# A change to a kernel

A Trainium2 kernel in raw Bass. Each change is traced through the code before it is run; then its result is given, and at the end why.

## The inputs

From the reference program:

~~~python
D_MODEL = 1024
BATCH = 1
SEQ = 256
DEPTH = 1
CHUNK = 64
D_MIX = D_MODEL
ATTN_HEADS = 8
ATTN_KV_HEADS = 2
HEAD_DIM = 64
ATTN_GROUP = ATTN_HEADS // ATTN_KV_HEADS
WINDOW = 128
WIN_CHUNKS = WINDOW // CHUNK
BAND = (WIN_CHUNKS + 1) * CHUNK
D_ATTN = ATTN_HEADS * HEAD_DIM
D_KV = ATTN_KV_HEADS * HEAD_DIM
POOL_WINDOWS = (2, 4, 8, 16)
POOL_GROUPS = len(POOL_WINDOWS)
D_POOL = D_MIX - D_ATTN
POOL_GROUP_DIM = D_POOL // POOL_GROUPS
D_IN = D_ATTN + 2 * D_KV + D_POOL
REL_BUCKETS = 32
REL_MAX_DIST = 128
PEER_KEYS = 128
PEER_EXPERTS = PEER_KEYS * PEER_KEYS
PEER_HEADS = 8
PEER_TOPK = 16
PEER_QDIM = 256
PEER_HALF = PEER_QDIM // 2
PEER_TOKEN_BLOCK = 128
EPS = 1e-6
NEG_INF = -1e30
N_HEADS = 8
HEAD_DIM_2 = D_MODEL // N_HEADS
ATTN_WIDTH = N_HEADS * HEAD_DIM_2
ROT_DIM = HEAD_DIM_2 // 4
ROPE_THETA = 500000.0
MOBA_BLOCK = 256
MOBA_TOPK = 3
Q_CHUNK = 32
LRU_WIDTH = D_MODEL
LRU_BLOCKS = 4
LRU_BLOCK_WIDTH = LRU_WIDTH // LRU_BLOCKS
CONV_WIDTH = 4
LRU_C = 8.0
def setup_inputs(seed=0):
    out = dict(first_inputs(seed))
    for name, value in second_inputs(seed + 1).items():
        if name != "x":
            out[name + "_2"] = value
    return out
def setup_inputs(seed=0):
    import zlib
    import numpy as np
    out = dict(_drawn_inputs(seed))
    spreads = {}
    factors = {'norm1_g': 3.441,
     'q_norm_g': 8.0,
     'k_norm_g': 8.0,
     'attn_sinks': 8.0,
     'pool_scale': 11.863,
     'norm2_g': 56.696,
     'b_rg_a_2': 64.0,
     'b_rg_i_2': 64.0,
     'rel_bias': 3.382,
     'attn_pre_norm_2': 6.232,
     'attn_post_norm_2': 32.027,
     'conv_b_2': 43.223,
     'mlp_pre_norm_2': 28.8,
     'mlp_post_norm_2': 33.855}
    for name, (base, spread) in spreads.items():
        noise = np.random.default_rng([zlib.crc32(name.encode()), seed]).standard_normal(out[name].shape)
        drawn = base * np.exp(spread * noise) if base else spread * noise
        out[name] = jnp.asarray(drawn.astype(out[name].dtype))
    for name, factor in factors.items():
        out[name] = (out[name] * factor).astype(out[name].dtype)
    return out
~~~

## The kernel

This version passes the check below. Parts that the changes do not touch are left out, as marked.

~~~python
import itertools
import math
from contextlib import ExitStack
import numpy as np
import concourse.bass as bass
from concourse import mybir
F32 = mybir.dt.float32
F32R = mybir.dt.float32r
U32 = mybir.dt.uint32
ALU = mybir.AluOpType
ACT = mybir.ActivationFunctionType
AX = mybir.AxisListType.X
P = 128
SEQ = 256
NT = SEQ // P
D = 1024
NC_ = D // P
EPS = 1e-6
NEG = -1e30
FLT_LOW = -3.0e38
HEADS = 8
# ... lines 22 to 31 left out
SLOTS = NT * TOPK
# ... lines 33 to 50 left out
W_BA, W_BL, W_OUT2, W_MLP, W_END = 90, 98, 106, 114, 178
F_P, F_PQ, F_X2, F_QK2, F_RG, F_G2, F_GATES = 0, 2, 18, 26, 42, 58, 66
F_BA, F_BL, F_UP = 82, 90, 98
C_N1, C_PS, C_AP, C_CW, C_CB, C_BA, C_BI, C_LAM, C_MP, C_QG, C_N2, C_END = 0, 8, 12, 20, 52, 60, 68, 76, 84, 92, 94, 102
def bc(ap, axis, n):
    a = ap.unsqueeze(axis)
    shape = list(a.shape)
    shape[axis] = n
    return a.broadcast_to(shape)
def topk_at(h, t):
    return (2 * h + t if h < 2 else h + 2) * TOPK_STAGES
def gates_at(h, t):
    return 2 * h + t + 1 if h < 2 else h + 3
# ... lines 64 to 80 stand in the diff
        def sb(name, shape, dt=F32):
            return ctx.enter_context(nc.sbuf_tensor(name, shape, dt))
        def sem(name):
            return ctx.enter_context(nc.semaphore(name))
        ps = ctx.enter_context(nc.psum_tensor("ps", [P, 8, 512], F32))
        def banks(b, n=1):
            return ps[:, b:b + n, :].rearrange("p b n -> p (b n)")
        ring = sb("ring", [P, RING, 1024])
        x = sb("x", [P, NT, D])
        xn = sb("xn", [P, NT, D])
        w_hl = sb("w_hl", [P, SPLIT, 2, NC_, P], F32R)
        extra_hl = sb("extra_hl", [P, 2, NC_, P], F32R)
        xT = sb("xT", [P, 2, NC_, SEQ], F32R)
# ... lines 94 to 96 left out
        late_hl = sb("late_hl", [P, 2, 2, NC_, P], F32R)
        yT = sb("yT", [P, 2, NC_, SEQ], F32R)
        with nc.sbuf_tensor("arena2", [P, 6144], F32) as arena2:
            pass
        pq_hl = sb("pq_hl", [P, 2, 2, NC_, P], F32R)
        sb("arena2_upper", [P, 2048])
        bias = sb("bias", [P, HEADS, SEQ])
        causal = sb("causal", [P, SEQ])
        prob = sb("prob", [P, 3072])
        row_gain = sb("row_gain", [P, D])
        ident = sb("ident", [P, P])
        cols = sb("cols", [P, C_END])
        sinks = sb("sinks", [P, HEADS])
        rel_sb = sb("rel_sb", [32, HEADS])
        iota16 = sb("iota16", [P, TOPK])
        ssq = sb("ssq", [P, NT])
        part_ssq = sb("part_ssq", [P, NT])
# ... lines 114 to 119 stand in the diff
        rinv = sb("rinv", [P, NT])
        qk_ss = sb("qk_ss", [P, 2 * 10])
        qk_root = sb("qk_root", [P, 2 * 10])
        qk_inv = sb("qk_inv", [P, 2, 10])
        mx = sb("mx", [P, NT, HEADS])
        negm = sb("negm", [P, NT, HEADS])
        den = sb("den", [P, NT, HEADS])
# ... lines 127 to 131 left out
        def view(buf, at, *dims):
            n = math.prod(dims)
# ... lines 134 to 147 left out
        uv_ring = view(arena, 0, GRING, 2 * D)
# ... lines 149 to 154 left out
        v2 = xn
# ... lines 156 to 160 left out
        rope_cos = bias[0:ROT, 0, :]
        rope_sin = bias[0:ROT, 1, :]
# ... lines 163 to 166 left out
        def prob_group(b, g):
# ... lines 168 to 173 left out
            return bias[:, 2 * g - 8:2 * g - 6, :].rearrange("p a b -> p (a b)")
        bias_flat = bias[:].rearrange("p h k -> p (h k)")
# ... lines 176 to 199 left out
        x_ld = [sem(f"x_ld{t}") for t in range(NT)]
        cols_ld, sinks_ld, pool_ld, row_ld, cst_ld, subk_ld = map(
            sem, ("cols_ld", "sinks_ld", "pool_ld", "row_ld", "cst_ld", "subk_ld"))
        rel_st, bias_ld, out_st = map(sem, ("rel_st", "bias_ld", "out_st"))
        w_ready = [sem(f"w_ready{i}") for i in range(RING)]
        w_used, w_hi, w_lo, rgw_ld = map(sem, ("w_used", "w_hi", "w_lo", "rgw_ld"))
        const_ready = sem("const_ready")
# ... lines 207 to 212 stand in the diff
        qksq_done, v1_done, qkms, qkroot, qkinv_s, qn_done = map(
            sem, ("qksq_done", "v1_done", "qkms", "qkroot", "qkinv_s", "qn_done"))
        rg_done, proj_evac, gated_evac = map(sem, ("rg_done", "proj_evac", "gated_evac"))
        qkT_done, qkT_evac = sem("qkT_done"), sem("qkT_evac")
        pool_mm, q_pool_done, band_mm, pool_evac, pool_lo = map(
            sem, ("pool_mm", "q_pool_done", "band_mm", "pool_evac", "pool_lo"))
        q0_mm, q0_rows, q0_turned, q0_evac = map(sem, ("q0_mm", "q0_rows", "q0_turned", "q0_evac"))
        sc0_done, sc0_evac, half_sq = map(sem, ("sc0_done", "sc0_evac", "half_sq"))
        s_done, s_evac, mx_step, negm_done, exp_done, den_step, p_done = map(
            sem, ("s_done", "s_evac", "mx_step", "negm_done", "exp_done", "den_step", "p_done"))
        pT_done, pT_evac, pv_done, aT_done, aT_lo = map(
            sem, ("pT_done", "pT_evac", "pv_done", "aT_done", "aT_lo"))
        mix_added = sem("mix_added")
        spx, spa = sem("spx"), sem("spa")
        sc_done, sc_evac = sem("sc_done"), sem("sc_evac")
        tk, half_decoded, first_index = sem("tk"), sem("half_decoded"), sem("first_index")
        ex_done, gates_done = sem("ex_done"), sem("gates_done")
        uv_ready = [sem(f"uv_ready{i}") for i in range(GRING)]
        dots_done, gel_done, w_done, diag_made, v_used = map(
            sem, ("dots_done", "gel_done", "w_done", "diag_made", "v_used"))
        x2_done = sem("x2_done")
        last_diag = sem("last_diag")
        v2_act, v2_dve = sem("v2_act"), sem("v2_dve")
        swap_ld = [sem(f"swap_ld{n}") for n in range(2)]
        rope_step, rope_done, g_evac = map(sem, ("rope_step", "rope_done", "g_evac"))
        conv_step, a_done, th_done, lru_step, sqrt_done, hl_done, hid_sq = map(
            sem, ("conv_step", "a_done", "th_done", "lru_step", "sqrt_done", "hl_done", "hid_sq"))
        hl_hi, hl_lo, hid_hi = sem("hl_hi"), sem("hl_lo"), sem("hid_hi")
# ... lines 241 to 247 stand in the diff
        sink_top, row_top, esink = (lambda t: small(0, t)), (lambda t: small(1, t)), (lambda t: small(2, t))
        def turn_bank(b, g):
            return 4 + g % 2 if b else (0, 1, 2, 3, 6, 7)[g]
        def split_pair(n):
            if n in (W_P + 2, W_P + 3):
                return pq_hl[:, n - W_P - 2]
# ... lines 254 to 257 left out
            if n in (W_OUT + 2, W_PQ + 2) or n >= W_MLP and (n - W_MLP) % 16 == 0:
                return extra_hl
            if n >= W_MLP and (n - W_MLP) % 16 == 1:
# ... lines 261 to 276 left out
        passed = {nc.gpsimd.engine: sem("passed_pool"), nc.vector.engine: sem("passed_dve")}
        block = ctx.enter_context(nc.Block())
        @block.sync
        def _(sp_):
            for t in range(NT):
                sp_.dma_start(x[:, t, :], A["x"][:, t, :]).then_inc(x_ld[t], 16)
            for n in range(RING):
                sp_.dma_start(ring[:, n, :], A["weights"][n]).then_inc(w_ready[n], 16)
            def next_weight(n):
                sp_.wait_ge(w_lo, n - RING + 1)
                sp_.dma_start(ring[:, n % RING, :], A["weights"][n]).then_inc(w_ready[n % RING], 16)
            sp_.dma_start(sinks[:], A["sinks"].broadcast_to([P, HEADS])).then_inc(sinks_ld, 16)
            sp_.wait_ge(rel_cp, 1)
            sp_.dma_start(rel_dram, rel_tab[0:HEADS, :]).then_inc(rel_st, 16)
            for n in range(RING, W_X2):
                next_weight(n)
                if n == 10:
                    sp_.dma_start(pool_w[:], A["pool_w"]).then_inc(pool_ld, 16)
                    sp_.dma_start(band[:], A["band"]).then_inc(pool_ld, 16)
                if n == 12:
                    sp_.dma_start(row_gain[:], A["norm2_g"].broadcast_to([P, D])).then_inc(row_ld, 16)
                if n == 14:
                    sp_.dma_start(subk[:], A["subkeys"]).then_inc(subk_ld, 16)
            last = PH * SLOTS - 1
            sp_.wait_ge(uv_ready[last % GRING], 16 * (last // GRING + 1))
            with sp_.Fori(0, (W_END - W_X2) // RING) as j:
                for s in range(RING):
                    n = W_X2 + s
                    sp_.wait_ge(w_lo, j * RING + (n - RING + 1))
                    sp_.dma_start(ring[:, n % RING, :], A["weights"][j * RING + n]).then_inc(w_ready[n % RING], 16)
        @block.gpsimd
        def _(pool):
# ... lines 309 to 311 left out
            pool.memset(eps_col[:], EPS).then_inc(spare_set, 1)
# ... lines 313 to 329 left out
            def gather(h, c):
# ... lines 331 to 333 left out
                pool.indirect_dma_start(uv_slot(n), None, A["peer_uv"],
                                        bass.IndirectOffsetOnAxis(idx_all[:, h, c:c + 1], 0))\
                    .then_inc(uv_ready[n % GRING], 16)
            for h in range(PH):
                for c in range(SLOTS):
# ... lines 339 to 342 left out
                    elif h < 2 and (c == TOPK or c == (h == 0)):
                        pool.wait_ge(half_decoded, 9 * (2 * h + c // TOPK + 1))
                    elif h < 2 and c % (TOPK // 2) == 0:
                        pool.wait_ge(tk, topk_at(h, c // TOPK) + TOPK_STAGES)
                    elif c == 0:
# ... lines 348 to 358 left out
            with pool.Fori(0, (W_MLP - W_X2) // 8 - 1) as i:
                for n in range(W_X2 + 8, W_X2 + 16):
                    split_lo(n, i)
            with pool.Fori(0, (W_END - W_MLP) // 16) as i:
                for n in range(W_MLP, W_MLP + 16):
                    split_lo(n, i, 16)
        @block.scalar
        def _(act):
            act.dma_start(cols[:], A["cols"]).then_inc(cols_ld, 16)
            act.dma_start(onehot[:], A["onehot"]).then_inc(cst_ld, 16)
            act.dma_start(rel_sb[:], A["rel_bias"]).then_inc(cst_ld, 16)
            def square_sum(t, src):
                act.activation(xn[:, t, :], src, ACT.Square, accum_out=ssq[:, t:t + 1]).then_inc(sq_done, 1)
            tables = itertools.count()
            def load_table(func):
# ... lines 374 to 376 left out
                act.activation(root_spare[:], eps_col[:], func).then_inc(table_asked, 1)
            def load_root_table():
                load_table(ACT.Sqrt)
            def square_root(r, t):
                act.wait_ge(sq_done, norm_at(r, t) + 1)
                eps = eps_col[:]
                if r == 1:
                    act.wait_ge(half_sq, 2 * t + 2)
                    eps = half_eps[:, t:t + 1]
                if (r, t) in PARTS:
                    act.wait_ge(part_sq, part_at(r, t) + 2)
                    eps = part_eps[:, t:t + 1]
                act.activation(root[:, t:t + 1], ssq[:, t:t + 1], ACT.Sqrt, bias=eps,
                               scale=1.0 / D).then_inc(root_done, 1)
# ... lines 391 to 397 stand in the diff
            def split_hi(n, i=None, step=8):
                def at(value, scale):
                    return value if i is None else i * scale + value
                act.wait_ge(w_ready[n % RING], at(16 * (n // RING + 1), step // RING * 16))
                if n >= SPLIT and n not in OWN_HOME:
                    act.wait_ge(w_used, at(PRIOR.get(n, n - SPLIT) + 1, step))
                act.activation(split_pair(n)[:, 0], raw(n), ACT.Identity).then_inc(w_hi, 1)
            def evac_xT(k, t, gain, chunks=range(NC_)):
                for c in chunks:
                    if c % 4 == 0:
                        act.wait_ge(tr_done, 4 * k + 2 * t + c // 4 + 1)
                    i = act.activation(xT[:, 0, c, t * P:(t + 1) * P],
                                       tr_banks(k, t)[:, c * P:(c + 1) * P], ACT.Identity,
                                       scale=1.0 if gain is None else cols[:, gain + c:gain + c + 1])
                    if c % 4 == 3:
                        i.then_inc(xT_act, 1)
            def evac_proj(f, dst, func=ACT.Identity, bias=0.0):
                return act.activation(dst, banks(f % 2)[:, 0:SEQ], func, bias=bias)
# ... lines 416 to 419 left out
            square_root(0, 0)
            act.wait_ge(cols_ld, 16)
            split_hi(0)
            square_root(0, 1)
            evac_xT(0, 0, C_N1)
            split_hi(1)
            evac_xT(0, 1, C_N1, range(0, 4))
            split_hi(2)
            evac_xT(0, 1, C_N1, range(4, NC_))
            act.wait_ge(rel_st, 16)
            act.dma_start(bias[:], bass.AP(tensor=rel_dram.tensor, offset=1,
# ... lines 431 to 436 left out
            for t in range(NT):
                act.activation(qk_sq[:, t, 0:512], banks(4 + t), ACT.Square).then_inc(qksq_done, 1)
                act.activation(qk_sq[:, t, 512:640], banks(6 + t)[:, 0:P], ACT.Square).then_inc(qksq_done, 1)
# ... lines 440 to 445 left out
            act.activation(qk_root[:], qk_ss[:], ACT.Sqrt, bias=eps_col[:], scale=1.0 / HD).then_inc(qkroot, 1)
            act.wait_ge(spx, 2)
            act.activation(sp[:, 1, :], sp[:, 0, :], ACT.Exp).then_inc(spa, 1)
            def pool_features(g):
                act.wait_ge(w_used, W_P + g + 1)
                evac_proj(F_P + g, pp[:, g, :]).then_inc(proj_evac, 1)
            act.wait_ge(qkT_done, 1)
            act.activation(qT[:, 0].rearrange("p a b -> p (a b)"), banks(2), ACT.Identity,
                           scale=cols[:, C_QG:C_QG + 1]).then_inc(qkT_evac, 1)
            act.wait_ge(qkT_done, 2)
            act.activation(kT[:], banks(3)[:, 0:SEQ], ACT.Identity,
                           scale=cols[:, C_QG + 1:C_QG + 2]).then_inc(qkT_evac, 1)
# ... lines 458 to 462 left out
            act.activation(qT[:, 1].rearrange("p a b -> p (a b)"), banks(4), ACT.Identity,
                           scale=cols[:, C_QG:C_QG + 1]).then_inc(qkT_evac, 1)
# ... lines 465 to 469 left out
            def exponentials(b, t, midway=None):
                act.wait_ge(negm_done, 2 * b + t + 1)
                for h in range(HEADS):
# ... lines 473 to 475 left out
                    i = act.activation(to, prob_view(t)[:, h, :], ACT.Exp,
                                       bias=negm[:, t, h:h + 1], accum_out=den[:, t, h:h + 1])
# ... lines 478 to 484 left out
            def heads_out(t, kv):
                n = 2 * t + kv
                act.wait_ge(pv_done, n + 1)
                src = banks(n).rearrange("p (c r n) -> p c r n", c=2, r=2)
                for r in range(2):
                    rows = slice(r * HD, (r + 1) * HD)
                    i = act.activation(yT[rows, 0, 2 * kv:2 * kv + 2, t * P:(t + 1) * P], src[rows, :, r, :],
                                       ACT.Identity)
# ... lines 493 to 496 left out
            def pooled_out(t):
                act.wait_ge(band_mm, t + 1)
                for g in range(4):
                    act.activation(yT[:, 0, 4 + g, t * P:(t + 1) * P], banks(1 if t else 6)[:, g * P:(g + 1) * P], ACT.Identity,
                                   scale=cols[:, C_PS + g:C_PS + g + 1]).then_inc(pool_evac, 1)
# ... lines 502 to 514 left out
            def mix_first_square(t):
                act.wait_ge(mix_added, 2 * t + 1)
                act.activation(xn[:, t, 0:512], x[:, t, 0:512], ACT.Square,
                               accum_out=half_ssq[:, t:t + 1]).then_inc(half_sq, 1)
                act.wait_ge(half_sq, 2 * t + 1)
                act.activation(half_eps[:, t:t + 1], half_ssq[:, t:t + 1], ACT.Identity, bias=eps_col[:],
                               scale=1.0 / D).then_inc(half_sq, 1)
            def mix_second_square(t):
                act.wait_ge(mix_added, 2 * t + 2)
                act.activation(xn[:, t, 512:D], x[:, t, 512:D], ACT.Square,
                               accum_out=ssq[:, t:t + 1]).then_inc(sq_done, 1)
                square_root(1, t)
            mix_first_square(0)
            evac_xT(1, 0, C_N2)
            mix_second_square(0)
            pool_rows_out(1)
            def query(m):
                act.wait_ge(w_used, W_PQ + m + 1)
                act.activation(qpT[:, m // 2 % 2, m % 2, :], banks((F_PQ + m) % 2)[:, 0:SEQ],
                               ACT.Identity).then_inc(proj_evac, 1)
# ... lines 535 to 547 left out
            def scores_out(hh):
                act.wait_ge(sc_done, hh)
                act.activation(sc_all[:, hh, :], banks(6 + hh % 2), ACT.Identity).then_inc(sc_evac, 1)
            def gate_exps(h, tiles=range(NT)):
# ... lines 552 to 555 left out
                for t in tiles:
                    act.activation(ex[:, h % 2, t, :], best[:, t, :], ACT.Exp, bias=nbest[:, t:t + 1],
                                   scale=rinv[:, t:t + 1], accum_out=exs[:, h % 2, t:t + 1]).then_inc(ex_done, 1)
            def x2_square(t):
                if t == 0:
                    act.wait_ge(v_used, PH * SLOTS - TOPK)
                    act.activation(xn[:, 0, :], banks(2, 2), ACT.Square, accum_out=ssq[:, 0:1]).then_inc(sq_done, 1)
                else:
                    act.wait_ge(first_half_done, 1)
                    first_half_square(2, 1, banks(4))
                    act.wait_ge(v_used, PH * SLOTS)
                    second_half_square(1, banks(5))
            def weights(n, count, turn):
# ... lines 569 to 574 left out
                act.wait_ge(gel_done, turn)
                for m in range(n, n + count):
                    act.activation(wts[:, turn_cols(m, 1)], gel[:, turn_cols(m, 1)], ACT.Identity,
                                   scale=gates[:, h % 2, m % SLOTS:m % SLOTS + 1]).then_inc(w_done, 1)
                for m in range(n, n + count):
# ... lines 580 to 582 left out
                    act.activation(diag[:, m % GRING, :], ident[:], ACT.Identity,
                                   scale=wts[:, turn_cols(m, 1)]).then_inc(diag_made, 1)
            def pair_weights(h, p):
# ... lines 586 to 590 left out
                if n == PH * SLOTS - LAST:
                    evac_xT(2, 0, C_AP, range(4, 8))
# ... lines 593 to 604 left out
            evac_xT(1, 1, C_N2)
# ... lines 606 to 620 left out
            for h in range(PH):
                for p in range(SLOTS // 2):
# ... lines 623 to 648 left out
                    if h == PH - 1 and p == 0:
                        act.wait_ge(tk, topk_at(PH - 1, 0) + TOPK_STAGES)
                        act.dma_start(rope_cos, A["rope_cos"]).then_inc(cst_ld, 16)
                        act.dma_start(rope_sin, A["rope_sin"]).then_inc(cst_ld, 16)
                    if h == PH - 1 and p == 10:
                        x2_square(0)
                        square_root(2, 0)
                    if h == PH - 1 and p == 13:
                        evac_xT(2, 0, C_AP, range(4))
            load_root_table()
            x2_square(1)
            square_root(2, 1)
            split_hi(W_X2)
            evac_xT(2, 1, C_AP)
            for n in range(W_X2 + 1, W_X2 + AHEAD):
                split_hi(n)
            for m in range(8):
                split_hi(W_X2 + m + AHEAD)
                act.wait_ge(w_used, W_X2 + m + 1)
                act.activation(xc[:, m, :], banks((F_X2 + m) % 2)[:, 0:SEQ], ACT.Identity,
                               scale=cols[:, C_CW + 24 + m:C_CW + 25 + m],
                               bias=cols[:, C_CB + m:C_CB + m + 1]).then_inc(proj_evac, 1)
# ... lines 671 to 674 left out
            def swap_rows(n):
                act.wait_ge(proj_evac, F_QK2 + 8 * n + 8)
                for lo in range(2):
                    swap_half(n, lo)
            for m in range(16):
                split_hi(W_QK2 + m + AHEAD)
                if m == 0:
                    act.dma_start(rg_w, A["rg_weights"]).then_inc(rgw_ld, 16)
                if m == 4:
                    act.dma_start(row_gain[:], A["attn_post"].broadcast_to([P, D])).then_inc(row_ld, 16)
# ... lines 685 to 689 left out
                evac_proj(F_QK2 + m, projT[:, m, :]).then_inc(proj_evac, 1)
            act.wait_ge(proj_evac, F_QK2 + 16)
            for f in range(16):
                dst, col = (Rg, C_BA) if f < 8 else (Ig, C_BI)
                act.wait_ge(rg_done, f + 1)
                evac_proj(F_RG + f, dst[:, f % 8, :], ACT.Sigmoid,
                          cols[:, col + f % 8:col + f % 8 + 1]).then_inc(proj_evac, 1)
# ... lines 697 to 699 left out
            act.wait_ge(proj_evac, F_RG + 16)
            act.wait_ge(rope_done, 1)
            for c in range(8):
                act.activation(a_buf[:, c, :], Rg[:, c, :], ACT.Exp, scale=s8[:, c:c + 1]).then_inc(a_done, 1)
                if c % 4 == 3:
                    split_hi(W_G2 + AHEAD + 1 + c // 4)
            for c in range(8):
                act.wait_ge(a_done, c + 1)
                act.activation(Rg[:, c, :], Rg[:, c, :], ACT.Tanh, scale=s8n[:, c:c + 1]).then_inc(th_done, 1)
# ... lines 709 to 718 left out
            act.activation(projT[:, 24:32, :], projT[:, 24:32, :], ACT.Gelu_apprx_tanh).then_inc(proj_evac, 8)
# ... lines 720 to 724 left out
            def gate_evacs(ms):
                for m in ms:
                    split_hi(W_GATES + m + AHEAD)
                    act.wait_ge(w_used, W_GATES + m + 1)
                    evac_proj(F_GATES + m, projT[:, 32 + m, :], ACT.Sigmoid).then_inc(proj_evac, 1)
            gate_evacs(range(5))
            for turn in range(3):
                evac_probT(1, range(2 * turn, 2 * turn + 2))
                gate_evacs(range(5 + turn, 6 + turn))
# ... lines 734 to 736 left out
            for n, b in enumerate((2, 3, 6, 7)):
                act.wait_ge(pv_done, 4 + n + 1)
                act.activation(yT[:, 0, 2 * n:2 * n + 2, :].rearrange("p a b -> p (a b)"), banks(b),
                               ACT.Identity).then_inc(aT_done, 1)
# ... lines 741 to 743 left out
            act.wait_ge(w_used, W_GATES + 16)
            for m in range(8):
                act.activation(xT[:, 0, m, :], xc[:, m, :], ACT.Identity).then_inc(hl_hi, 1)
                split_hi(W_BA + AHEAD + 1 + m)
            for n in range(W_BA + AHEAD + 9, W_MLP + 2):
                split_hi(n)
# ... lines 750 to 780 stand in the diff
                        split_hi(W_MLP + m + AHEAD, i, 16)
                    elif W_MLP + 16 * i + m + AHEAD < W_END:
                        split_hi(W_MLP + 16 * i + m + AHEAD)
                    if m < 8:
                        act.wait_ge(w_used, i * 16 + (W_MLP + m + 1))
                        act.activation(hid[:, m, :], banks((F_UP + m) % 2)[:, 0:SEQ], ACT.Relu).then_inc(proj_evac, 1)
                        act.wait_ge(hid_sq, i * 8 + (m + 1))
                        act.activation(yT[:, 0, m, :], banks((F_UP + m) % 2)[:, 0:SEQ], ACT.Identity).then_inc(hid_hi, 1)
            with act.Fori(0, 3) as i:
# ... lines 790 to 795 stand in the diff
            for t in range(NT):
                for half in range(2):
                    act.wait_ge(post_step, 4 + 2 * t + half + 1)
                    act.dma_start(out[t][:, HALVES[half]], x[:, t, HALVES[half]]).then_inc(out_st, 16)
            act.wait_ge(out_st, 16 * NT * 2)
        @block.vector
        def _(dve):
            def rstd(r, t):
                dve.wait_ge(root_done, norm_at(r, t) + 1)
                dve.reciprocal(rinv[:, t:t + 1], root[:, t:t + 1]).then_inc(inv_done, 1)
                dve.wait_ge(inv_done, norm_at(r, t) + 1)
            def normalised(t, src=None, with_gain=False):
                if with_gain:
                    for half in range(2):
                        at = slice(half * 512, (half + 1) * 512)
                        dve.scalar_tensor_tensor(out=xn[:, t, at], in0=x[:, t, at], scalar=rinv[:, t:t + 1],
                                                 in1=row_gain[:, at], op0=ALU.mult, op1=ALU.mult).then_inc(xn_done, 1)
                else:
                    dve.tensor_scalar(xn[:, t, :], x[:, t, :] if src is None else src, rinv[:, t:t + 1], None,
                                      ALU.mult).then_inc(xn_done, 1)
            def normalised_halves(t, src):
                for at in HALVES:
                    dve.tensor_scalar(xn[:, t, at], src[:, at], rinv[:, t:t + 1], None, ALU.mult).then_inc(xn_done, 1)
            def split_lo(pair, c, src):
                return dve.tensor_tensor(pair[:, 1, c, :], src, pair[:, 0, c, :].bitcast(F32), ALU.subtract)
            def evac_xT(k, t, gain, chunks=range(NC_)):
                for c in chunks:
                    if c % 4 == 0:
                        dve.wait_ge(xT_act, 4 * k + 2 * t + c // 4 + 1)
                    src = tr_banks(k, t)[:, c * P:(c + 1) * P]
                    i = dve.scalar_tensor_tensor(out=xT[:, 1, c, t * P:(t + 1) * P], in0=src,
                                                 scalar=1.0 if gain is None else cols[:, gain + c:gain + c + 1],
                                                 in1=xT[:, 0, c, t * P:(t + 1) * P].bitcast(F32),
                                                 op0=ALU.mult, op1=ALU.subtract)
                    if c % 4 == 3:
                        i.then_inc(xT_dve, 1)
# ... lines 832 to 836 left out
            rstd(0, 0)
            normalised(0)
            dve.wait_ge(x_ld[1], 16)
            dve.tensor_tensor_reduce(xn[:, 1, :], x[:, 1, :], x[:, 1, :], 1.0, 0.0, ALU.mult, ALU.add,
                                     ssq[:, 1:2]).then_inc(sq_done, 1)
            rstd(0, 1)
            normalised(1)
            evac_xT(0, 0, C_N1, range(0, 4))
            dve.wait_ge(rel_mm, 1)
            dve.tensor_copy(rel_tab[0:HEADS, :], banks(7)[0:HEADS, 0:REL_N]).then_inc(rel_cp, 1)
            evac_xT(0, 0, C_N1, range(4, NC_))
            evac_xT(0, 1, C_N1)
# ... lines 849 to 870 left out
            dve.memset(bias[0:CHUNK, :, 0:CHUNK], NEG)
            dve.memset(bias[CHUNK:P, :, 3 * CHUNK:], NEG).then_inc(const_ready, 1)
# ... lines 873 to 893 left out
            def scores_in(b, t, src, part, scale, add):
                k = P * (t + 1)
                dve.scalar_tensor_tensor(out=prob_view(t)[:, part], in0=src.rearrange("p (h k) -> p h k", k=k),
                                         scalar=scale, in1=add(SEQ - k), op0=ALU.mult, op1=ALU.add).then_inc(s_evac, 1)
# ... lines 898 to 919 left out
            def probabilities(b, t, part=slice(0, HEADS)):
                src = prob_view(t)
                if b == 0 and t == 0:
                    src = banks(5, 2).rearrange("p (h k) -> p h k", k=P)
                dve.tensor_tensor(prob_view(t)[:, part], src[:, part],
# ... lines 925 to 927 left out
            def block1_scores(n, t, part):
                dve.wait_ge(s_done, n + 1)
                scores_in(0, t, banks((5, 2, 6)[n], 2), part, HD ** -0.5, lambda off: bias[:, part, SEQ - 1 - off::-1])
# ... lines 931 to 940 left out
            def heads_lo(t, kv):
                n = 2 * t + kv
                dve.wait_ge(aT_done, n + 1)
                src = banks(n).rearrange("p (c r n) -> p c r n", c=2, r=2)
                for r in range(2):
                    rows = slice(r * HD, (r + 1) * HD)
                    at = (slice(2 * kv, 2 * kv + 2), slice(t * P, (t + 1) * P))
                    i = dve.tensor_tensor(yT[(rows, 1) + at], src[rows, :, r, :],
# ... lines 949 to 971 left out
            evac_xT(1, 0, C_N2)
            for heads in (slice(0, 4), slice(4, 8)):
                probabilities(0, 1, heads)
            dve.wait_ge(row_ld, 16)
            rstd(1, 0)
# ... lines 977 to 998 left out
            def topk_stage(h, stage, tiles=(0, 1), ks=slice(0, TOPK)):
# ... lines 1000 to 1014 left out
                elif stage == 1:
                    for r, t, half in lanes:
                        i = dve.max_index(ixu[:, r, 0:8], vals[:, t, half, 0:8], sc[:, r, :])
                elif stage == 2:
                    for r, t, half in lanes:
                        i = dve.match_replace(scw2[:, r, :], vals[:, t, half, 0:8], sc[:, r, :], FLT_LOW)
                elif stage == 3:
                    for r, t, half in lanes:
                        i = dve.max(vals[:, t, half, 8:16], scw2[:, r, :])
                elif stage == 4:
                    for r, t, half in lanes:
                        i = dve.max_index(ixu[:, r, 8:16], vals[:, t, half, 8:16], scw2[:, r, :])
                elif stage == 5:
# ... lines 1028 to 1031 left out
                elif stage == 6:
                    for t in tiles:
                        i = dve.max(best[:, t, 0:8], cand[:, t, :])
                elif stage == 7:
# ... lines 1036 to 1041 left out
                elif stage == 8:
                    for t in tiles:
                        i = dve.max(best[:, t, 8:16], cand2[:, t, :])
                elif stage == 9:
# ... lines 1046 to 1082 left out
            def next_eight(h, t, steps):
                for k in steps:
                    if k < 4:
                        topk_stage(h, k + 2, (t,))
                    elif k == 4:
# ... lines 1088 to 1104 left out
            def topk_steps(h, p):
# ... lines 1106 to 1108 left out
                elif h == 0 and 5 <= p < 9:
# ... lines 1110 to 1112 left out
                elif h == 0 and p == 11:
                    first_eight(1, 0)
                elif h == 0 and 12 <= p < 16:
                    next_eight(1, 0, NEXT_STEPS[p - 12])
                elif h == 1 and p == 0:
                    first_eight(1, 1)
                elif h == 1 and 1 <= p < 5:
                    next_eight(1, 1, NEXT_STEPS[p - 1])
                elif h == 1 and 5 <= p < 12:
# ... lines 1122 to 1132 left out
            def expert_dot(h, c):
                n = h * SLOTS + c
                u = uv_slot(n)[:, 0:D]
                dve.wait_ge(uv_ready[n % GRING], 16 * (n // GRING + 1))
                dve.tensor_tensor_reduce(u, u, xn[:, c // TOPK, :], 1.0, 0.0, ALU.mult, ALU.add,
# ... lines 1138 to 1140 left out
            def expert_pair(h, p):
# ... lines 1142 to 1148 left out
                else:
                    expert_dot(h, c)
                    last_diagonal(h, c, last)
                    if last == 0:
                        evac_xT(2, 0, C_AP, range(4))
# ... lines 1154 to 1177 left out
            evac_xT(1, 1, C_N2)
            expert_dot(0, 4)
            expert_dot(0, 5)
            for h in range(PH):
                for p in range(SLOTS // 2):
# ... lines 1183 to 1185 left out
                    if h == 0 and p == 5:
                        rstd(1, 1)
# ... lines 1188 to 1194 left out
                    if h == PH - 1 and p == 11:
                        rstd(2, 0)
                        normalised(0, banks(2, 2))
                        keep_sums(0)
                    if h == PH - 1 and p == 15:
                        evac_xT(2, 0, C_AP, range(4, 8))
# ... lines 1201 to 1204 left out
            rstd(2, 1)
            normalised_halves(1, banks(4, 2))
            evac_xT(2, 1, C_AP)
            keep_sums(1)
            for m in range(8):
                for back in (1, 2, 3):
                    if back == 1:
                        dve.wait_ge(proj_evac, F_X2 + m + 1)
# ... lines 1213 to 1259 left out
            dve.wait_ge(proj_evac, F_G2 + 8)
# ... lines 1261 to 1281 left out
            def gained(r, n, t, half):
                if half == 0:
                    dve.wait_ge(part_sq, part_at(r, t) + 1)
                else:
                    dve.wait_ge(sq_done, norm_at(r, t) + 1)
                sums = banks(4 + 2 * t + half)
                dve.tensor_tensor(sums, sums, row_gain[:, HALVES[half]], ALU.mult).then_inc(gained_done, 1)
            def new_x(r, n, t):
                rstd(r, t)
                dve.wait_ge(gained_done, 4 * n + 2 * t + 2)
                for half, at in enumerate(HALVES):
                    dve.scalar_tensor_tensor(out=x[:, t, at], in0=banks(4 + 2 * t + half), scalar=rinv[:, t:t + 1],
                                             in1=x[:, t, at], op0=ALU.mult, op1=ALU.add).then_inc(post_step, 1)
            dve.wait_ge(row_ld, 32)
# ... lines 1296 to 1311 stand in the diff
                    dve.wait_ge(proj_evac, i * 8 + (F_BA + m + 1))
                    dve.tensor_tensor(up, up, hid[:, m, :], ALU.mult).then_inc(hid_sq, 1)
                    dve.wait_ge(hid_hi, i * 8 + (m + 1))
                    split_lo(yT, m, up).then_inc(hid_done, 1)
# ... lines 1316 to 1332 stand in the diff
                        i.then_inc(tr_done, 1)
            def weight(n, turn=None):
                pe.wait_ge(w_lo, n + 1 if turn is None else turn * 8 + (n + 1))
                return split_pair(n)
            def matmul3(dst, lhs, rhs, start, stop):
                pe.matmul(dst, lhs[0], rhs[0], start=start, stop=False)
# ... lines 1339 to 1342 left out
            def product(f, n, rhs, wait, turn=None, chunks=range(NC_)):
                w = weight(n, turn)
                wait()
                for c in chunks:
                    i = matmul3(banks(f % 2)[:, 0:SEQ], parts(w, c), rhs(c),
                                c == 0, c == NC_ - 1)
                if c == NC_ - 1:
                    i.then_inc(w_used, 1)
            xTc = lambda c: parts(xT, c, slice(None))
# ... lines 1352 to 1358 stand in the diff
            evacuated = lambda f, turn=None: (lambda: pe.wait_ge(
                proj_evac, f - 1 if turn is None else turn * 8 + (f - 1)))
            def row_half(w, lhs, t, half, first, last):
                return matmul3(banks(4 + 2 * t + half).rearrange("p (c n) -> p c n", n=P), lhs,
                               parts(w, slice(4 * half, 4 * half + 4)), first, last)
            def row_product(n, lhs, first, last):
# ... lines 1365 to 1395 left out
            for n in range(4):
                w = weight(W_Q + n)
                for t in range(NT):
                    if n % 2 == 0:
                        pe.wait_ge(xT_dve, 2 * t + n // 2 + 1)
# ... lines 1401 to 1416 left out
            def pool_features(g, chunks=range(NC_)):
                product(F_P + g, W_P + g, xTc, evacuated(F_P + g) if g >= 2 else (lambda: None), chunks=chunks)
# ... lines 1419 to 1454 left out
            pool_features(1, range(4, NC_))
# ... lines 1456 to 1465 left out
            pe.wait_ge(proj_evac, F_P + 4)
# ... lines 1467 to 1509 left out
            def keep_busy(count, bank):
                for _ in range(count):
                    pe.matmul(banks(bank)[:, 0:SEQ], ident[:], causal[:], start=True, stop=True)
            head_rows(0)
            def first_queries(t):
                for c in range(NC_):
                    w = weight(W_PQ + c // 4)
                    if c % 4 == 0:
                        pe.wait_ge(xT_dve, 4 + 2 * t + c // 4 + 1)
                    i = matmul3(banks(6 * t)[:, 0:SEQ].rearrange("p (c n) -> p c n", n=P),
                                parts(xT, c, slice(t * P, (t + 1) * P)),
                                parts(w, slice(c % 4 * 2, c % 4 * 2 + 2)), c == 0, c == NC_ - 1)
# ... lines 1522 to 1538 left out
            keep_busy(5, 3)
# ... lines 1540 to 1557 left out
            def query_product(m):
                product(F_PQ + m, W_PQ + m, xTc, evacuated(F_PQ + m))
            def key_scores(m):
                hh, p = m // 2, m % 2
                pe.wait_ge(proj_evac, F_PQ + m + 1)
# ... lines 1563 to 1571 left out
            def expert(n):
# ... lines 1573 to 1578 left out
                for half in range(2):
                    j = pe.matmul(banks(2 + 2 * t + half), diag[:, n % GRING, :],
                                  uv_slot(n)[:, D + half * 512:D + (half + 1) * 512],
# ... lines 1582 to 1615 left out
            keep_busy(4, 6)
            pe.wait_ge(x2_done, 1)
            transposes(2, 1)
            keep_busy(3, 6)
            for m in range(8):
                f = F_X2 + m
                product(f, W_X2 + m, fresh_xTc(2) if m == 0 else xTc,
                        evacuated(f) if m < 2 else (lambda: pe.wait_ge(conv_step, 3 * (m - 1))))
            for m in range(16):
                f = F_QK2 + m
                product(f, W_QK2 + m, xTc,
# ... lines 1627 to 1629 left out
            for kind in range(2):
                for m in range(8):
# ... lines 1632 to 1634 left out
                    pe.wait_ge(proj_evac, f - 1)
# ... lines 1636 to 1640 left out
            def g_product(m):
                product(F_G2 + m, W_G2 + m, xTc,
# ... lines 1643 to 1656 left out
            for c in range(NC_):
                row_product(W_V2 + c, lambda t: parts(xT, c, slice(t * P, (t + 1) * P)), c == 0, c == 7)
            for m in range(5):
                product(F_GATES + m, W_GATES + m, xTc,
# ... lines 1661 to 1663 left out
            for turn in range(3):
                prob_transposes(1, range(2 * turn, 2 * turn + 2))
                product(F_GATES + 5 + turn, W_GATES + 5 + turn, xTc, evacuated(F_GATES + 5 + turn))
# ... lines 1667 to 1676 left out
            for m in range(8, 16):
                product(F_GATES + m, W_GATES + m, xTc, evacuated(F_GATES + m))
            pe.wait_ge(aT_lo, 8)
            for m in range(8):
                product(F_BA + m, W_BA + m, yTc,
                        evacuated(F_BA + m) if m < 2 else (lambda: pe.wait_ge(gated_evac, m - 1)))
            def fresh_hl(c):
                pe.wait_ge(hl_lo, c + 1)
                return xTc(c)
            for m in range(8):
                product(F_BL + m, W_BL + m, xTc if m else fresh_hl,
                        (lambda: pe.wait_ge(merged_done, 3 * (m - 1))) if m >= 2 else (lambda: pe.wait_ge(gated_evac, 8)))
            for c in range(4):
                pe.wait_ge(merged_done, 3 * c + 3)
                row_product(W_OUT2 + c, lambda t: parts(yT, c, slice(t * P, (t + 1) * P)), c == 0, False)
# ... lines 1692 to 1708 stand in the diff
                    for t in range(NT):
                        for half in range(2):
                            j = row_half(w, parts(yT, m, slice(t * P, (t + 1) * P)), t, half,
                                         i == 0 and m == 0, False)
                    j.then_inc(w_used, 1)
            def hidden(m):
                pe.wait_ge(hid_done, 8 * 3 + m + 1)
            row_products_by_tile([(W_END - 8 + m, m) for m in range(4, 8)], rows_of_yT, hidden)
def t5_buckets():
    rel = REL_LO + np.arange(REL_N)
    n = np.abs(rel)
    large = 8 + (np.log(np.maximum(n, 1).astype(np.float32) / np.float32(8)) / np.float32(math.log(16))
# ... lines 1721 to 1725 left out
def kernel(**inputs):
# ... lines 1727 to 1734 left out
    down = g["w_mlp_down_2"][0].reshape(32, P, D)
    mlp = [t for i in range(4) for t in (up[8 * i:8 * i + 8], down[8 * i:8 * i + 8])]
    stream = [
# ... lines 1738 to 1740 left out
        g["w_out"][0].reshape(8, P, D)[[4, 5, 6, 7, 0, 1, 2, 3]],
# ... lines 1742 to 1746 left out
        w2[:, 2048:3072].reshape(8, P, D),
# ... lines 1748 to 1750 left out
        g["w_out_2"][0].reshape(8, P, D),
# ... lines 1752 to 1766 left out
    arrays = {
        "x": g["x"][0].reshape(NT, P, D).transpose(1, 0, 2),
# ... lines 1769 to 1774 left out
        "mlp_post": g["mlp_post_norm_2"],
# ... lines 1776 to 1791 left out
    out = nc.dram_tensor("out_x", (NT, P, D), F32, kind="ExternalOutput").ap()
    build(nc, aps, out)
    r = _run(nc, [feed], core_ids=[0])
    return r.results[0]["out_x"].reshape(1, SEQ, D)
~~~

## The check

Each version is built for the chip and then run in the instruction-level simulator with its race detector on. The run must end, and the outputs must be finite and agree with the reference within bounds. A version can fail by a data race, a semaphore race, a deadlock, NaN or inf, wrong values, a read of memory that it has not written, or a refusal by the build. The simulator fills memory that was never written with NaN and refuses most reads of bytes that still belong to an earlier tile.

## Change 1, to the kernel above

~~~diff
--- before.py
+++ after.py
@@ -64,17 +64,15 @@
 def xn_at(k, t, half=1):
     if k == 0:
         return t + 1
-    if k == 2:
-        return 7 if t == 0 else 8 + half
-    return (2 if k == 1 else 9) + 2 * t + half + 1
+    return 3 + 2 * t + half if k == 1 else 7 if t == 0 else 8 + half
 def p_at(b, t, hh=0):
     return 4 + t if b else 1 if t == 0 else 2 + hh
 HALVES = [slice(0, 512), slice(512, 1024)]
-PARTS = [(2, 1), (3, 0), (3, 1), (4, 0), (4, 1), (5, 0), (5, 1)]
+PARTS = [(2, 1), (3, 0), (3, 1), (4, 0), (4, 1)]
 def part_at(r, t):
     return 2 * PARTS.index((r, t))
 def norm_at(r, t):
-    return 6 + 2 * t + (r - 3) if r in (3, 4) else 2 * r + t
+    return 2 * r + t
 def build(nc, A, out):
     ctx = ExitStack()
     with ctx:
@@ -114,6 +112,9 @@
         part_eps = sb("part_eps", [P, NT])
         half_ssq = sb("half_ssq", [P, NT])
         half_eps = sb("half_eps", [P, NT])
+        new_ssq = sb("new_ssq", [P, NT])
+        new_mean = sb("new_mean", [P, NT])
+        mlp_eps = sb("mlp_eps", [P, NT])
         root_spare = sb("root_spare", [P, 1])
         eps_col = sb("eps_col", [P, 1])
         root = sb("root", [P, NT])
@@ -207,6 +208,7 @@
         spare_set = sem("spare_set")
         table_asked = sem("table_asked")
         sq_done, root_done, inv_done = map(sem, ("sq_done", "root_done", "inv_done"))
+        new_mean_step = sem("new_mean_step")
         part_sq, gained_done, first_half_done = map(sem, ("part_sq", "gained_done", "first_half_done"))
         xn_done, tr_done, xT_act, xT_dve = map(sem, ("xn_done", "tr_done", "xT_act", "xT_dve"))
         rel_mm, rel_cp = sem("rel_mm"), sem("rel_cp")
@@ -241,7 +243,7 @@
         gt_step, merged_done, sums_done = sem("gt_step"), sem("merged_done"), sem("sums_done")
         post_step, hid_done = map(sem, ("post_step", "hid_done"))
         def tr_banks(k, t):
-            return banks(0 if k == 1 else 2 * t, 2)
+            return banks(0 if k == 1 else 2 + 2 * t if k == 3 else 2 * t, 2)
         def small(k, t):
             at = 448 + 16 * k + 8 * t
             return banks(7)[:, at:at + HEADS]
@@ -391,7 +393,8 @@
             def first_half_square(r, t, src):
                 act.activation(xn[:, t, 0:512], src, ACT.Square, accum_out=part_ssq[:, t:t + 1]).then_inc(part_sq, 1)
                 act.wait_ge(part_sq, part_at(r, t) + 1)
-                act.activation(part_eps[:, t:t + 1], part_ssq[:, t:t + 1], ACT.Identity, bias=eps_col[:],
+                act.activation(part_eps[:, t:t + 1], part_ssq[:, t:t + 1], ACT.Identity,
+                               bias=mlp_eps[:, t:t + 1] if r == 4 else eps_col[:],
                                scale=1.0 / D).then_inc(part_sq, 1)
             def second_half_square(t, src):
                 act.activation(xn[:, t, 512:D], src, ACT.Square, accum_out=ssq[:, t:t + 1]).then_inc(sq_done, 1)
@@ -750,31 +753,33 @@
             load_root_table()
             def first_sums(n, t):
                 act.wait_ge(sums_done, 3 + 3 * n + 2 * t + 1)
-                first_half_square(3 + 2 * n, t, banks(4 + 2 * t))
+                first_half_square(3 + n, t, banks(4 + 2 * t))
             def second_sums(n, t, last):
                 if t == 0:
                     act.wait_ge(sums_done, 3 + 3 * n + 2)
                 else:
                     act.wait_ge(w_used, last)
                 second_half_square(t, banks(5 + 2 * t))
-                square_root(3 + 2 * n, t)
-            def new_x_square(t):
-                act.wait_ge(post_step, 2 * t + 1)
-                first_half_square(4, t, x[:, t, 0:512])
+                square_root(3 + n, t)
+            def scaled_eps(t):
                 act.wait_ge(post_step, 2 * t + 2)
-                second_half_square(t, x[:, t, 512:D])
-                square_root(4, t)
+                act.activation(xn[:, t, :], x[:, t, :], ACT.Square, accum_out=new_ssq[:, t:t + 1]).then_inc(new_mean_step, 1)
+                act.wait_ge(new_mean_step, 3 * t + 1)
+                act.activation(new_mean[:, t:t + 1], new_ssq[:, t:t + 1], ACT.Identity, bias=eps_col[:],
+                               scale=1.0 / D).then_inc(new_mean_step, 1)
+                act.wait_ge(new_mean_step, 3 * t + 2)
+                act.activation(mlp_eps[:, t:t + 1], new_mean[:, t:t + 1], ACT.Square,
+                               scale=math.sqrt(EPS)).then_inc(new_mean_step, 1)
+                act.wait_ge(new_mean_step, 3 * t + 3)
             first_sums(0, 0)
             second_sums(0, 0, W_OUT2 + 8)
             first_sums(0, 1)
-            new_x_square(0)
             second_sums(0, 1, W_OUT2 + 8)
-            evac_xT(3, 0, C_MP, range(4))
-            new_x_square(1)
-            act.dma_start(row_gain[:], A["mlp_post"].broadcast_to([P, D])).then_inc(row_ld, 16)
-            evac_xT(3, 0, C_MP, range(4, 8))
+            evac_xT(3, 0, C_MP)
             evac_xT(3, 1, C_MP)
             split_hi(W_MLP + 2)
+            act.wait_ge(post_step, 4)
+            act.dma_start(row_gain[:], A["mlp_post"].broadcast_to([P, D])).then_inc(row_ld, 16)
             def mlp_turn(i):
                 for m in range(16):
                     if not isinstance(i, int):
@@ -790,6 +795,8 @@
                 mlp_turn(i)
             mlp_turn(3)
             load_root_table()
+            for t in range(NT):
+                scaled_eps(t)
             for t in range(NT):
                 first_sums(1, t)
                 second_sums(1, t, W_END)
@@ -1296,16 +1303,12 @@
             for half in range(2):
                 gained(3, 0, 0, half)
             new_x(3, 0, 0)
-            gained(3, 0, 1, 0)
-            rstd(4, 0)
-            normalised_halves(0, x[:, 0, :])
-            gained(3, 0, 1, 1)
+            for half in range(2):
+                gained(3, 0, 1, half)
             new_x(3, 0, 1)
-            evac_xT(3, 0, C_MP, range(4))
-            rstd(4, 1)
-            normalised_halves(1, x[:, 1, :])
-            evac_xT(3, 0, C_MP, range(4, 8))
-            evac_xT(3, 1, C_MP)
+            for chunks in (range(4), range(4, 8)):
+                for t in range(NT):
+                    evac_xT(3, t, C_MP, chunks)
             with dve.Fori(0, 4) as i:
                 for m in range(8):
                     up = banks((F_UP + m) % 2)[:, 0:SEQ]
@@ -1316,17 +1319,19 @@
             dve.wait_ge(row_ld, 48)
             for t in range(NT):
                 for half in range(2):
-                    gained(5, 1, t, half)
-                new_x(5, 1, t)
+                    gained(4, 1, t, half)
+                new_x(4, 1, t)
         @block.tensor
         def _(pe):
             def transposes(k, t):
                 for c in range(NC_):
                     if c % 4 == 0 and k == 1:
                         pe.wait_ge(mix_added, 2 * t + c // 4 + 1)
+                    elif c % 4 == 0 and k == 3:
+                        pe.wait_ge(post_step, 2 * t + c // 4 + 1)
                     elif c % 4 == 0:
                         pe.wait_ge(xn_done, xn_at(k, t, c // 4))
-                    src = x if k == 1 else xn
+                    src = x if k in (1, 3) else xn
                     i = pe.transpose(tr_banks(k, t)[:, c * P:(c + 1) * P],
                                      src[:, t, c * P:(c + 1) * P], ident[:])
                     if c % 4 == 3:
@@ -1352,7 +1357,7 @@
             def fresh_xTc(k):
                 def chunk(c):
                     if c % 2 == 0:
-                        pe.wait_ge(xT_dve, 4 * k + 2 + c // 4 + 1)
+                        pe.wait_ge(xT_dve, 4 * k + (2 + c // 4 + 1 if k == 2 else 2 * (c // 4) + 2))
                     return xTc(c)
                 return chunk
             yTc = lambda c: parts(yT, c, slice(None))
@@ -1692,17 +1697,20 @@
             def merged(c):
                 pe.wait_ge(merged_done, 3 * c + 3)
             row_products_by_tile([(W_OUT2 + c, c) for c in range(4, 8)], rows_of_yT, merged)
-            keep_busy(2, 2)
+            keep_busy(2, 0)
             transposes(3, 0)
-            keep_busy(7, 2)
+            keep_busy(7, 0)
             transposes(3, 1)
-            keep_busy(3, 4)
+            keep_busy(3, 0)
+            for chunks in (range(0, 4), range(4, NC_)):
+                for m in range(2):
+                    product(F_UP + m, W_MLP + m, fresh_xTc(3),
+                            lambda: pe.wait_ge(proj_evac, F_UP + m - 17), chunks=chunks)
             for i in range(4):
-                for m in range(8):
+                for m in range(0 if i else 2, 8):
                     turn = W_MLP + 16 * i
-                    product(F_UP + m, turn + m, fresh_xTc(3) if i == 0 and m == 0 else xTc,
-                            lambda: pe.wait_ge(hid_done, 8 * i + m - 1) if i or m >= 2 else
-                            pe.wait_ge(proj_evac, F_UP + m - 17))
+                    product(F_UP + m, turn + m, xTc, lambda: pe.wait_ge(hid_done, 8 * i + m - 1))
+                turn = W_MLP + 16 * i
                 for m in range(8 if i < 3 else 4):
                     w = weight(turn + 8 + m)
                     pe.wait_ge(hid_done, 8 * i + m + 1)
~~~

### Trace

1. The hunks, in order.
- `xn_at`, `PARTS`, `norm_at`: index arithmetic for `xn_done`, `part_sq`, `sq_done`, `root_done` and `inv_done`.
- `new_ssq`, `new_mean`, `mlp_eps`: three `[P, NT]` fp32 tensors, 8 bytes per partition each.
- `new_mean_step`: one more semaphore.
- `tr_banks`: k = 3 moves from banks 0-3 to banks 2-5.
- `first_half_square`: bias is `mlp_eps` when r == 4.
- ScalarE tail: `new_x_square` goes, `scaled_eps` comes; `evac_xT(3, ...)` is whole; the `row_gain` DMA waits for `post_step` 4.
- VectorE tail: no `rstd(4)` for a pre-norm; lo evacuations run by chunk half, then tile; the final norm becomes r = 4.
- TensorE `transposes`: k = 3 reads `x` on `post_step`.
- `fresh_xTc`: new threshold for k = 3.
- TensorE tail: `keep_busy` goes to bank 0; MLP columns 0 and 1 are computed in two chunk halves.

2. Is the algebra still right without the MLP pre-norm? The branch is `hid = Relu(u)`, then `up * hid`, so it is of degree 2 in its input. With s² = mean(x²) + EPS, the unnormalised branch is s² times the old one, row by row. The post norm divides by sqrt(mean(y²) + eps), so eps must become EPS·s⁴. `new_mean` is `new_ssq / D + EPS`, which is s². `ACT.Square` with `scale=math.sqrt(EPS)` gives EPS·s⁴, since an activation computes func(scale * in + bias). `part_eps` adds it to the first half's mean and `square_root` adds the second half. The column gain C_MP still enters through `evac_xT`. Equal up to rounding.

3. Norm counters. `norm_at` now gives 0..9 for (0,0)..(4,1). ScalarE posts `sq_done` for (3,0) as the 7th and (3,1) as the 8th, then (4,0) as 9 and (4,1) as 10. `rstd(3, 0)` waits `root_done` 7 and `rstd(3, 1)` waits 8; the VectorE order is the same. `gained(3, 0, 1, 1)` waits `sq_done` 8, posted after the square read bank 7. `part_at`: (2,1) 0, (3,0) 2, (3,1) 4, (4,0) 6, (4,1) 8. Each call adds two, and `square_root` waits for `part_at + 2`: 2, 4, 6, 8, 10. All agree. `xn_at` for k = 1 gives 3, 4, 5, 6 as before, and for k = 2 gives 7, 8, 9; k = 3 no longer calls it.

4. Do the transposes read finished rows? `new_x` writes half 0 of tile t at `post_step` 2t+1 and half 1 at 2t+2. `pe.wait_ge(post_step, 2 * t + c // 4 + 1)` asks for 1, 2, 3, 4. Chunks 0-3 are columns 0-511, which is half 0. Closed.

5. Are the banks free? Tile 0 goes to banks 2 and 3. Their last readers are the block 2 head outputs; TensorE waited `aT_lo` 8 before the BA products, while ScalarE's reads post `aT_done`. The lines that post this last `aT_lo` are left out, but bank 2 was already written at this point by `keep_busy(2, 2)`, and the same gate names bank 3. Tile 1 goes to banks 4 and 5, which hold tile 0's out-projection sums. `new_x(3, 0, 0)` reads both and posts `post_step` 1 and 2; the transposes of tile 1 wait for 3 and 4. Closed by those waits.

6. Could two engines meet in one bank during evacuation? ScalarE reads bank 2 after `tr_done` 13, posting `xT_act` 13; bank 3 posts 14; bank 4, 15; bank 5, 16. VectorE goes t0 low (needs 13), t1 low (15), t0 high (14), t1 high (16): banks 2, 4, 3, 5, each after ScalarE has left it. TensorE meanwhile writes only bank 0 or a later transpose bank. No collision of the kind that the Trainium skill's PSUM page describes.

7. `xT_dve` for k = 3 becomes 13 (t0 low), 14 (t1 low), 15 (t0 high), 16 (t1 high). `fresh_xTc(3)` waits 12 + 2·(c//4) + 2: 14 for c = 0 and 2, 16 for c = 4 and 6. Both tiles are covered. For k = 2 it gives 11 and 12, the old values.

8. Does `keep_busy(…, 0)` overwrite a live product? F_BL = 90, so BL products m = 0, 2, 4, 6 use bank 0. Before the call, `merged(7)` waits `merged_done` 24; the bank-reuse rule `3 * (m - 1)` says column m's bank is free at 3(m+1), so 24 frees all. Nobody reads the dummy sums, and the UP product restarts at c == 0 with start set.

9. Split UP products. m = 0 chunks 0-3 in bank 0, then m = 1 chunks 0-3 in bank 1, then chunks 4-7 of each. The open groups lie in different banks, so one start cannot clear the other's bits (the Trainium skill's PSUM page makes the zero region one bank). `w_used` is posted only when the last c is 7, so once per weight, 115 then 116. The waits are `proj_evac` 81 and 82, reached at the end of the gates (F_GATES + 16 = 82). The lambda reads m while m is current.

10. Could needing weight 115 before releasing 114 lock up? `range(W_BA + AHEAD + 9, W_MLP + 2)` has ScalarE split 114 and 115 before `first_sums(0, 0)`; neither can need a `w_used` of the MLP, since the products already followed that ScalarE work. The lo splits follow on GpSimd. No cycle.

11. Remaining trips: i = 0 runs m = 2..7 with `hid_done` 1..6; i = 1, m = 0 waits 7, the reader of the previous m = 6 in bank 0. `turn` is set again before the down loop. Down sums start in banks 4-7: banks 4 and 5 were released by `xT_dve` 16, banks 6 and 7 by `post_step` 4, both already waited for by TensorE.

12. Is `row_gain` reloaded too early? `post_step` 4 follows `gained_done` 4, so every reader has completed. No cycle either: `new_x(3, 0, 1)` needs only `square_root(3, 1)`, earlier on ScalarE. VectorE's `row_ld` 48 is the third load.

13. `scaled_eps` on ScalarE: each of its three steps is followed by a wait on its own count (3t+1, 3t+2, 3t+3), so `new_ssq`, `new_mean` and `mlp_eps` are complete before being read, and the scratch write of `xn` completes before `first_sums(1, t)` writes it again. `xn` has no later reader. Its read of `x` precedes `square_root(4, ·)`, which `new_x(4, 1, ·)` needs. Rewrites of `part_eps`, `ssq` and `root` come after `post_step` 4, which VectorE posts after its wait for `root_done` 8, hence after ScalarE's own reads of `part_eps` and `ssq` and after VectorE's read of `root`.

14. Space: 24 bytes of payload and one semaphore; no total can be formed, and the growth is small. Operands are fp32 `[P, 1]` columns as bias, legal for an activation.

15. No fault was found. The riskiest access is the tile 1 transpose into banks 4 and 5, closed by the `post_step` 3 and 4 waits on TensorE, with `xT_dve` 16 before the down sums reuse them. The forecast is a pass; the residue is in left-out lines that may use the renumbered helpers, and in rounding.

Verdict before the run: it passes the check (chance of passing: 88 in 100).

### Result

The version passed the check. It also gave the right result on a Trainium2 chip.

## Why change 1 passed

A near version failed with a data race:

~~~text
PsumBankConflict: PSUM bank conflict (core 0): PE WRITE(ps) and the earlier DVE READ(ps) both use PSUM bank 1, partitions 0-31, and nothing orders them: the earlier instruction is DVE instruction #1215 and engine PE is only synchronized with DVE instructions through #1211.
[cut]
~~~

From that version to this one:

~~~diff
--- before.py
+++ after.py
@@ -244,5 +244,5 @@
         post_step, hid_done = map(sem, ("post_step", "hid_done"))
         def tr_banks(k, t):
-            return banks(0 if k == 1 else 2 * t, 2)
+            return banks(0 if k == 1 else 2 + 2 * t if k == 3 else 2 * t, 2)
         def small(k, t):
             at = 448 + 16 * k + 8 * t
@@ -1698,9 +1698,9 @@
                 pe.wait_ge(merged_done, 3 * c + 3)
             row_products_by_tile([(W_OUT2 + c, c) for c in range(4, 8)], rows_of_yT, merged)
-            keep_busy(2, 2)
+            keep_busy(2, 0)
             transposes(3, 0)
-            keep_busy(7, 2)
+            keep_busy(7, 0)
             transposes(3, 1)
-            keep_busy(3, 4)
+            keep_busy(3, 0)
             for chunks in (range(0, 4), range(4, NC_)):
                 for m in range(2):
~~~

The split MLP products are the weak point. `fresh_xTc(3)` lets both column 0 (bank 0) and column 1 (bank 1) start their chunks 0-3 at `xT_dve` 14. At that count VectorE has finished only the low halves; the tile 0 high half (15) and tile 1 high half (16) are still to be read.

The near version returned `2 * t` for k = 3, so tile 0 lay in banks 0 and 1 and its high half in bank 1. Column 1's first matmul could then write bank 1 while VectorE read it. The message names that bank: PE is synchronized through DVE #1211, while the read is #1215. Each half is four `scalar_tensor_tensor` instructions, so likely #1211 ends the tile 1 low half and #1215 ends the tile 0 high half.

Here `2 + 2 * t if k == 3` puts the transposes in banks 2-5, so the late reads are in banks 3 and 5, apart from the products' banks 0 and 1. Both `keep_busy` moves to bank 0 after a transpose belong to this: `keep_busy(7, 2)` would overwrite tile 0 and `keep_busy(3, 4)` tile 1. The rule is from the message and the PSUM page: two engines on one bank and quadrant need an order.

The trace in hindsight. Step 6 carries the decision, since it places VectorE's reads in banks 2, 4, 3 and 5, but one clause is false: "TensorE meanwhile writes only bank 0 or a later transpose bank". Column 1's product writes bank 1 from `xT_dve` 14, before counts 15 and 16. Banks 3 and 5 are still being read then, so the conclusion stands, yet the trace never joined the threshold 14 of step 7 to the two open products of step 9, the pairing that failed in the near version. The other recounted numbers hold. Step 5 rested on left-out lines for the release of banks 2 and 3; the clean run settles that and the left-out users of the renumbered helpers.

To carry over. When a product is split so that it starts after half of an evacuation, list the PSUM banks the other engine still reads at that semaphore count and check that no product opened early writes one of them.
